# A change to a kernel

A Trainium2 kernel in raw Bass. Each change is traced through the code before it is run; then its result is given, and at the end why.

## The inputs

From the reference program:

~~~python
D_MODEL = 1024
BATCH = 1
SEQ = 512
DEPTH = 1
CTX_LEN = 256
GRID_W = 64
NORM_EPS = 1e-6
RW_HEAD = 64
RW_HEADS = D_MODEL // RW_HEAD
RW_DIM = RW_HEADS * RW_HEAD
RW_DECAY_LORA = 64
RW_AAA_LORA = 64
RW_GATE_LORA = 128
RW_GN_EPS = 64e-5
RW_COLS = 3 * RW_DIM + 2 * RW_DECAY_LORA + 2 * RW_AAA_LORA + RW_GATE_LORA
RW_SPLITS = (RW_DIM, 2 * RW_DIM, 3 * RW_DIM, 3 * RW_DIM + 2 * RW_DECAY_LORA, 3 * RW_DIM + 2 * RW_DECAY_LORA + 2 * RW_AAA_LORA)
SSM_DIM = 2 * D_MODEL
SSM_HEAD = 64
SSM_HEADS = SSM_DIM // SSM_HEAD
SSM_GROUPS = 4
SSM_HPG = SSM_HEADS // SSM_GROUPS
SSM_STATE = 128
SSM_CONV = 5
SSM_CHUNK = 128
SSM_BC = SSM_GROUPS * SSM_STATE
SSM_CONV_DIM = SSM_DIM + 2 * SSM_BC
SSM_COLS = SSM_DIM + SSM_CONV_DIM + 2 * SSM_HEADS
GATE_COLS = 2 * D_MODEL
N_IN = RW_COLS + SSM_COLS + GATE_COLS
IN_SPLITS = (RW_COLS, RW_COLS + SSM_COLS)
N_EXPERTS = 16
EXPERT_FF = 1024
EC_CAPACITY = 2
F32 = jnp.float32
DEPTH_2 = 2
N_MIXERS = 2
N_HGRN_LAYERS = DEPTH_2 // 2
def setup_inputs(seed=0):
    out = dict(first_inputs(seed))
    for name, value in second_inputs(seed + 1).items():
        if name != "x":
            out[name + "_2"] = value
    return out
def setup_inputs(seed=0):
    import zlib
    import numpy as np
    out = dict(_drawn_inputs(seed))
    spreads = {}
    factors = {'norm2_post': 8.0,
     'rw_w2': 3.039,
     'rw_a0': 3.124,
     'rw_ln_w': 6.165,
     'rw_ln_b': 5.531,
     'ssm_conv_b': 2.825,
     'ssm_d': 4.442,
     'ssm_norm': 4.393,
     'ctx_2': 3.279,
     'norm1_g_2': 4.995,
     'norm2_g_2': 2.816,
     'attn_q_gain_2': 8.0,
     'attn_k_gain_2': 8.0,
     'attn_sink_2': 8.0,
     'hgrn_o_gain_2': 8.0,
     'hgrn_lb_logits_2': 6.599,
     'ffn_conv_b_2': 8.0}
    for name, (base, spread) in spreads.items():
        noise = np.random.default_rng([zlib.crc32(name.encode()), seed]).standard_normal(out[name].shape)
        drawn = base * np.exp(spread * noise) if base else spread * noise
        out[name] = jnp.asarray(drawn.astype(out[name].dtype))
    for name, factor in factors.items():
        out[name] = (out[name] * factor).astype(out[name].dtype)
    return out
~~~

## The kernel

This version passes the check below. Parts that the changes do not touch are left out, as marked.

~~~python
from contextlib import ExitStack
import numpy as np
import concourse.bass as bass
from concourse import mybir
F32 = mybir.dt.float32
F32R = mybir.dt.float32r
ALU = mybir.AluOpType
ACT = mybir.ActivationFunctionType
AX = mybir.AxisListType.X
P = 128
BANK = 512
class Stage(ExitStack):
# ... lines 13 to 15 left out
    def sem(self, name):
        self.sems.append(self.nc.alloc_semaphore(name))
        return self.sems[-1]
# ... lines 19 to 27 left out
LAT, CTX = 512, 256
TOK = LAT + CTX
CH = 128
SHIFTED = LAT + 1 + CTX
PADDED = SHIFTED + 2
C_DECAY = float(np.exp(-0.5))
K_T, V_T, XW_T, XA_T, XBC_T, DT_T, R_T, XG_T, Z_T, GATE_T = 0, 8, 16, 17, 18, 42, 43, 51, 52, 68
def rwkv(nc, pt, loras, params, edges, consts, ya):
    w2, a2, g2 = loras
    TILES, LEVELS, RAW = KD, 7, TOK + 3
    ORDER = ((4, 5, 0, 1, 2, 3), (5, 4, 3, 2, 1, 0))
    PIECES = ((0, LAT, 0), (LAT, TOK, 1))
    BA, BR, KA, KR = 0, 24, 40, 64
    with Stage(nc) as ctx:
        def sb(n, shape, dt=F32):
            return ctx.enter_context(nc.sbuf_tensor(f"rw_{n}", shape, dt))
        def sem(n):
            return ctx.sem(f"rw_{n}")
        raw = sb("raw", [P, 3, RAW])
        small = sb("small", [P, 3, TOK])
        rk = sb("rk", [P, 2, TOK])
        val = sb("val", [P, 2, TOK])
        par, col, edge = sb("par", [P, 2, 16]), sb("col", [P, 2, 8]), sb("edge", [P, 8])
        edge_col = sb("edge_col", [P, 4])
        lora_w = sb("lora_w", [P, 2, 3, P])
        ident, blockones, centre = sb("ident", [P, CH]), sb("blockones", [P, CH]), sb("centre", [P, CH])
        tiny = sb("tiny", [P, 4])
        mask_g = sb("mask_g", [P, 2, 4, CH])
        mask_x = sb("mask_x", [P, LEVELS, 3, 64], mybir.dt.uint8)
        keep = sb("keep", [P, 6 * (CH + 1)])
        work = sb("work", [P, 4, 2, 6, CH + 1])
        halves = sb("halves", [P, 2, 2, TOK])
        kk, rstd = sb("kk", [P, TOK]), sb("rstd", [P, TOK])
        bonus = sb("bonus", [P, 2, LAT])
        ar = sb("ar", [P, 2, 6, 2, CH])
        bk = sb("bk", [P, 2, 2, 6, CH])
        mg = sb("mg", [P, 80, CH])
        vt, bkt = sb("vt", [P, 6, CH]), sb("bkt", [P, 6, 2, 2, CH])
        av = sb("av", [P, 2, 6, 2, CH])
        mt, g0 = sb("mt", [P, 4, 2, CH]), sb("g0", [P, 4, 2, CH])
        st, sf = sb("st", [P, 5, 2, CH]), sb("sf", [P, 2, CH])
        fac = sb("fac", [P, 2, 6])
        ys, yq, outp = sb("ys", [P, LAT]), sb("yq", [P, LAT]), sb("outp", [P, LAT])
        big = ctx.enter_context(nc.psum_tensor("rw_big", [P, 8, BANK], F32))
        flat = big[:].rearrange("p b n -> p (b n)")
        sig, run, up, down = (work[:, n] for n in range(4))
        aa, keff = halves[:, 0], halves[:, 1]
        bm, km = bk[:, 0], bk[:, 1]
        wu = bk[:].rearrange("p a d c n -> p (a d c n)").rearrange("p (c d w h k) -> p c d w h k", c=6, d=2, w=2, h=2)
        W_F = 4 * 2 * 6 * (CH + 1)
        H_F = 2 * 2 * TOK
        xs_at, xt_at = 0, 24 * CH
        def work_ap(off, dims):
            return bass.AP(work, off, [[W_F, P]] + dims)
        def split(lv):
            w = 1 << lv
            blocks = [[2 * w, 64 // w]] if w < 64 else []
            return blocks + ([[1, w]] if w > 1 or not blocks else [])
        def packed(lv):
            w = 1 << lv
            blocks = [[w, 64 // w]] if w < 64 else []
            return blocks + ([[1, w]] if w > 1 or not blocks else [])
        def t1_ap(buf, off, dims):
            return bass.AP(halves, buf * 8 * CH + off, [[H_F, P]] + dims)
        def bank(n):
            return big[:, n]
        def bank_ap(n, off, dims):
            return bass.AP(big, n * BANK + off, [[8 * BANK, P]] + dims)
        def slot(kind, d, c, h):
            return kind + d * (12 if kind in (BA, KA) else 8) + 2 * c + h
        T_BANK, X_BANK, XT_BANK, HOP, Y = (0, 1), (2, 3), (4, 5), 6, 7
        UNITS = [(lv, u) for lv in range(LEVELS) for u in range(3)]
        N_UNITS = len(UNITS)
        const_in, edge_in, raw_in, par_in = sem("const_in"), sem("edge_in"), sem("raw_in"), sem("par_in")
        cleared, edge_shifted, edge_done, shifted, centre_done, bonus_done = (sem(n) for n in ("cleared", "edge_shifted", "edge_done", "shifted", "centre_done", "bonus_done"))
# ... lines 103 to 112 stand in the diff
            @block.sync
            def _(sp):
                for dst, src in ((ident[:], consts["ident"]), (blockones[:], consts["blockones"]), (mask_x[:], consts["mask_x"]),
                                 (mask_g[:], consts["mask_g"].rearrange("p d (k n) -> p d k n", k=4)),
                                 (keep[:], consts["keep"].rearrange("p c n -> p (c n)")), (edge[:], edges)):
                    sp.dma_start(dst, src).then_inc(const_in, 16)
                def streams(n, row, count):
                    for a, b, o in PIECES[:count]:
                        yield raw[:, n, a + 1 + o:b + 1 + o], pt[row, :, a:b]
                sp.wait_ge(cleared, 1)
                for n, (row, count) in enumerate(((XW_T, 2), (XA_T, 2), (XG_T, 1))):
                    for dst, src in streams(n, row, count):
                        sp.dma_start(dst, src).then_inc(edge_in, 16)
                for i in range(TILES):
                    if i:
                        sp.wait_ge(shifted, i)
                    else:
                        sp.wait_ge(edge_shifted, 1)
                    for n, (row, count) in enumerate(((R_T, 1), (K_T, 2), (V_T, 2))):
                        for dst, src in streams(n, row + i, count):
                            sp.dma_start(dst, src).then_inc(raw_in, 16)
                    if i >= 2:
                        sp.wait_ge(out_done, i - 1)
                        sp.dma_start(ya[i - 2], outp[:]).then_inc(stored, 16)
                    sp.dma_start(par[:, i % 2], params[i]).then_inc(par_in, 16)
                    for n, w in enumerate((w2, a2, g2)):
                        sp.dma_start(lora_w[:, i % 2, n], w[:, i * P:(i + 1) * P]).then_inc(par_in, 16)
                for i in range(TILES - 2, TILES):
                    sp.wait_ge(out_done, i + 1)
                    sp.dma_start(ya[i], outp[:]).then_inc(stored, 16)
                sp.wait_ge(stored, 16 * TILES)
            @block.gpsimd
            def _(pool):
                pool.memset(raw[:], 0.0)
                pool.memset(tiny[:, 0:1], -1e-12)
                pool.memset(tiny[:, 1:2], 64e-5)
                pool.memset(tiny[:, 2:3], 1e-12)
                pool.drain().then_inc(cleared, 1)
                def weigh_centre(i):
                    s = i % 2
                    mu = par[:, s, 0:6].rearrange("p (n m) -> p n m", m=2)
                    pool.wait_ge(par_in, 64 * i + 64)
                    pool.tensor_tensor(col[:, s, 0:3], mu[:, :, 0], mu[:, :, 1], ALU.add)
                    pool.tensor_scalar(col[:, s, 7:8], par[:, s, 11:12], -1.0, 1.0, ALU.mult, ALU.add)
                    pool.drain()
                    pool.tensor_scalar(col[:, s, 0:3], col[:, s, 0:3], -1.0, 1.0, ALU.mult, ALU.add)
                    pool.drain()
                    pool.wait_ge(raw_in, 80 * i + 80)
                    for n in range(3):
                        for a, b, o in PIECES[:1 + (n > 0)]:
                            last = pool.tensor_scalar(shifted_part(s, n, a, b), raw[:, n, a + 1 + o:b + 1 + o], col[:, s, n:n + 1], None, ALU.mult)
# ... lines 164 to 169 stand in the diff
                    last.then_inc(eye_done, 1)
                    if i + 1 < TILES:
                        pool.wait_ge(bonus_done, i + 1)
                        weigh_centre(i + 1)
            @block.vector
            def _(dve):
                def edges_shift():
                    dve.wait_ge(const_in, 16 * 6)
                    e = edge[:].rearrange("p (n m) -> p n m", m=2)
                    dve.tensor_tensor(edge_col[:, 0:3], e[:, 0:3, 0], e[:, 0:3, 1], ALU.add)
                    dve.scalar_tensor_tensor(centre[:], blockones[:], -1.0 / 64, ident[:], ALU.mult, ALU.add)
                    dve.drain()
                    dve.tensor_scalar(edge_col[:, 0:3], edge_col[:, 0:3], -1.0, 1.0, ALU.mult, ALU.add)
                    dve.drain()
                    dve.wait_ge(edge_in, 16 * 5)
                    pieces = [(n, a, b, o) for n in range(3) for a, b, o in PIECES[:2 - n // 2]]
                    for n, a, b, o in pieces:
                        dve.tensor_scalar(small[:, n, a:b], raw[:, n, a + 1 + o:b + 1 + o], edge_col[:, n:n + 1], None, ALU.mult)
                    for m in range(2):
                        dve.drain()
                        for n, a, b, o in pieces:
                            last = dve.scalar_tensor_tensor(small[:, n, a:b], raw[:, n, a + 2 * m + o:b + 2 * m + o], edge[:, 2 * n + m:2 * n + m + 1],
                                                            small[:, n, a:b], ALU.mult, ALU.add)
                    last.then_inc(edge_shifted, 1)
                def shift_step(i, k):
                    m, q = divmod(k, 5)
                    s, n = i % 2, (q + 1) // 2
                    a, b, o = PIECES[q in (2, 4)]
                    if k == 0:
                        dve.wait_ge(centre_done, i + 1)
                    if k == 5:
                        dve.drain()
                    out = shifted_part(s, n, a, b)
                    step = dve.scalar_tensor_tensor(out, raw[:, n, a + 2 * m + o:b + 2 * m + o], par[:, s, 2 * n + m:2 * n + m + 1], out, ALU.mult, ALU.add)
                    if k == 9:
                        step.then_inc(shifted, 1)
                def hops(i):
                    for n in range(1, 5):
                        for d in range(2):
                            f = fac[:, d, ORDER[d][n]:ORDER[d][n] + 1]
                            dve.scalar_tensor_tensor(sf[:, d], st[:, n - 1, d], f, g0[:, n - 1, d], ALU.mult, ALU.add)
                        dve.drain()
                        dve.wait_ge(hop_ready, 4 * i + n)
                        for d in range(2):
                            f = fac[:, d, ORDER[d][n]:ORDER[d][n] + 1]
                            dve.scalar_tensor_tensor(st[:, n, d], big[:, HOP, (n % 2 * 2 + d) * CH:(n % 2 * 2 + d + 1) * CH], f, sf[:, d], ALU.mult, ALU.add)
                        dve.drain().then_inc(hop_done, 1)
                def readout(i, step):
                    s = i % 2
                    if step == 0:
                        dve.wait_ge(yr_done, i + 1)
                        dve.tensor_tensor(ys[:], bank(HOP), yq[:], ALU.mult).then_inc(cent_used, 1)
                    elif step == 1:
                        dve.drain()
                        dve.tensor_scalar(ys[:], ys[:], par[:, s, 13:14], par[:, s, 14:15], ALU.mult, ALU.add)
                    elif step == 2:
                        dve.wait_ge(bg_ready, i + 1)
                        dve.tensor_tensor(yq[:], bank(HOP), val[:, s, 0:LAT], ALU.mult)
                    elif step == 3:
                        dve.drain()
                        dve.tensor_tensor(ys[:], ys[:], yq[:], ALU.add)
                    else:
                        dve.drain()
                        if i:
                            dve.wait_ge(stored, 16 * i)
                        dve.tensor_tensor(outp[:], bank(Y), ys[:], ALU.mult).then_inc(out_done, 1)
                def prepare(i):
                    s = i % 2
                    dve.memset(sig[:, :, :, 0:1], 0.0)
                    dve.drain()
                    flat_of = lambda t, d: t[:, d].rearrange("p c n -> p (c n)")
                    for d in range(2):
                        dve.wait_ge(sig_done, 2 * i + d + 1)
                        dve.tensor_tensor_scan(flat_of(run, d), keep[:], flat_of(sig, d), 0.0, ALU.mult, ALU.add)
                    dve.drain()
                    for d in range(2):
                        dve.tensor_tensor(sig[:, d], run[:, d], run[:, d, :, 64:65].to_broadcast([P, 6, CH + 1]), ALU.subtract).then_inc(run_ready, 1)
                    for d in range(2):
                        dve.wait_ge(aa_done, 2 * i + d + 1)
# ... lines 249 to 259 stand in the diff
                    if i:
                        dve.wait_ge(y_ready, i)
                    for d in range(2):
# ... lines 263 to 279 stand in the diff
                        for h in range(2):
                            bank_j = bank(2 * d + h)
                            if c < 4:
                                out = bass.AP(mg, slot(BA, d, c, h) * CH, [[80 * CH, P], [40 * CH, 2], [(24 - 4 * d) * CH, 2], [1, CH]])
                                four = "p (a b n) -> p a b n"
                                dve.tensor_tensor(out, bank_j.rearrange(four, a=2, b=2), mask_g[:, d].rearrange("p (a b) n -> p a b n", b=2), ALU.mult).then_inc(g_masked, 1)
                            else:
                                out = bass.AP(mg, slot(BA, d, c, h) * CH, [[80 * CH, P], [40 * CH, 2], [1, CH]])
                                strict = mask_g[:, d].rearrange("p (a b) n -> p a b n", b=2)[:, :, 0]
                                dve.tensor_tensor(out, bank_j[:, 0:2 * CH].rearrange("p (a n) -> p a n", a=2), strict, ALU.mult).then_inc(g_masked, 1)
                def choose(out, data, lv, first):
                    mask = bass.AP(mask_x, lv * 192 + 64 * first, [[LEVELS * 192, P], [64, 2], [0, 4]] + packed(lv))
                    return dve.copy_predicated(out, mask, data)
                def update(i, n):
                    lv, u = UNITS[n]
                    w = 1 << lv
                    xs_out = work_ap(xs_at + u * 4 * CH, [[12 * CH + w, 2], [CH, 4]] + split(lv))
                    xt_out = work_ap(xt_at + u * 4 * CH + w, [[12 * CH - w, 2], [CH, 4]] + split(lv))
                    if u == 0:
                        dve.drain()
                    if lv == 0:
                        dve.wait_ge(t_ready, N_UNITS * i + n + 1)
                        choose(xs_out, bank_ap(T_BANK[n % 2], 0, [[256, 2], [64, 4]] + packed(lv)), lv, 0)
                        straight = bass.AP(mg, slot(BA, 0, 2 * u, 0) * CH + w, [[80 * CH, P], [12 * CH - w, 2], [CH, 4]] + split(lv))
                        choose(xt_out, straight, lv, 1).then_inc(x_updated, 1)
                        return
                    dve.wait_ge(xx_ready, 18 * i + n - 2)
                    if lv < LEVELS - 1:
                        choose(xs_out, bank_ap(X_BANK[n % 2], 0, [[256, 2], [64, 4]] + packed(lv)), lv, 0)
                    choose(xt_out, bank_ap(XT_BANK[n % 2], 0, [[256, 2], [64, 4]] + packed(lv)), lv, 1).then_inc(x_updated, 1)
                def post(i, c, d):
                    k = 2 * c + d
                    n = ORDER[d].index(c)
                    b = bank(2 + k % 4)
                    dve.wait_ge(post_ready, 12 * i + k + 1)
                    if 1 <= n < 5:
                        last = dve.tensor_tensor(mt[:, n - 1, d], b[:, 0:CH], blockones[:], ALU.mult)
                    if c < 4:
                        last = dve.tensor_tensor(ar[:, d, c, 1], b[:, CH:2 * CH], ar[:, d, c, 1], ALU.add)
                    if n < 5:
                        out = g0[:, n - 1, d] if n else st[:, 0, d]
                        last = dve.scalar_tensor_tensor(out, b[:, 2 * CH:3 * CH], fac[:, d, c:c + 1], blockones[:], ALU.mult, ALU.mult)
                    last.then_inc(post_done, 1)
                edges_shift()
                dve.wait_ge(cleared, 1)
                for k in range(10):
                    shift_step(0, k)
                for i in range(TILES):
                    if i:
                        dve.drain()
                        hops(i - 1)
                    prepare(i)
                    for c in range(6):
                        mask_products(i, c)
                        if c == 0:
                            dve.tensor_tensor(bonus[:, i % 2], keff[:, 0, 0:LAT], keff[:, 1, 0:LAT], ALU.add)
                        elif c == 1:
                            dve.scalar_tensor_tensor(bonus[:, i % 2], rk[:, 0, 0:LAT], par[:, i % 2, 12:13], bonus[:, i % 2], ALU.mult, ALU.mult).then_inc(bonus_done, 1)
                        if i and c:
                            readout(i - 1, c - 1)
                        elif not c:
                            dve.drain()
                    dve.wait_ge(eye_done, i + 1)
                    for n in range(N_UNITS):
                        update(i, n)
                        if i + 1 < TILES and 3 <= n < 13:
                            shift_step(i + 1, n - 3)
                    for c in range(6):
                        for d in range(2):
                            post(i, c, d)
                dve.drain()
                hops(TILES - 1)
                for step in range(5):
                    readout(TILES - 1, step)
            @block.scalar
            def _(act):
# ... lines 356 to 369 left out
                def prepare(i):
                    s = i % 2
                    act.wait_ge(shifted, i + 1)
                    act.activation(rstd[:], rk[:, 1], ACT.Square, scale=par[:, s, 10:11]).then_inc(sq_done, 1)
# ... lines 374 to 389 left out
                    for d in range(2):
                        act.wait_ge(run_ready, 2 * i + d + 1)
                        act.activation(up[:, d], sig[:, d], ACT.Exp, scale=-C_DECAY)
                        act.activation(down[:, d], sig[:, d], ACT.Exp, scale=C_DECAY).then_inc(decays_done, 1)
# ... lines 394 to 414 left out
                    act.wait_ge(t_ready, N_UNITS * i + n + 1)
                    if n >= 5:
                        act.wait_ge(xx_ready, 18 * i + n - 4)
                    act.copy(t1_ap(n % 2, 0, [[4 * CH + w, 2], [CH, 4]] + split(lv)),
                             bank_ap(T_BANK[n % 2], 0, [[256, 2], [64, 4]] + packed(lv))).then_inc(t_copied, 1)
                act.wait_ge(cleared, 1)
                act.wait_ge(const_in, 16 * 6)
                for i in range(TILES):
                    act.wait_ge(par_in, 64 * i + 64)
                    prepare(i)
                    for k in range(14):
                        evict_transposed(i, k)
                    for u in range(3):
                        copy_values(i, u)
                    for n in range(3, N_UNITS):
                        copy_t(i, n)
                    act.preload_act_table_set("sigmoid_and_others")
                    for c in range(6):
                        act.wait_ge(wu_ready, 6 * i + c + 1)
                        act.copy(wu[:, c].rearrange("p d w h k -> p (d w h k)"), bank(c % 2)).then_inc(wu_copied, 1)
                act.preload_act_table_set("natural_log_exp_and_others")
                y_copy(TILES - 1)
                y_square(TILES - 1)
                y_rstd(TILES - 1)
            @block.tensor
            def _(pe):
                HALF = ((0, 64), (64, 128))
                def lora(m, i, ready):
                    for a, b, _ in PIECES:
                        for d in range(2):
                            rows = slice(64 * d, 64 * d + 64)
                            last = pe.matmul(flat[:, 1024 * d + a:1024 * d + b], lora_w[rows, i % 2, m], small[rows, m, a:b], start=True, stop=True)
                    last.then_inc(ready, 1)
                def hop(i, n):
                    if n > 1:
                        pe.wait_ge(hop_done, 4 * i + n - 1)
                    for d in range(2):
                        last = pe.matmul(big[:, HOP, (n % 2 * 2 + d) * CH:(n % 2 * 2 + d + 1) * CH], mt[:, n - 1, d], st[:, n - 1, d], start=True, stop=True)
                    last.then_inc(hop_ready, 1)
                def outputs(i):
                    pe.wait_ge(hop_done, 4 * i + 4)
                    for c in range(4):
                        for d in range(2):
                            n = ORDER[d].index(c)
                            last = pe.matmul(big[:, Y, c * CH:(c + 1) * CH], st[:, n - 1, d], ar[:, d, c, 1], start=False, stop=c == 3 and d == 1)
                    last.then_inc(y_ready, 1)
                def centred(i):
                    pe.wait_ge(ys_done, i + 1)
                    pe.matmul(bank(HOP), centre[:], ys[:], start=True, stop=True).then_inc(cent_ready, 1)
                def variance(i):
                    pe.wait_ge(yq_done, i + 1)
                    pe.matmul(bank(Y), blockones[:], yq[:], start=True, stop=True).then_inc(var_ready, 1)
                def bonus_gate(i):
                    pe.wait_ge(cent_used, i + 1)
                    pe.wait_ge(yr_done, i + 1)
                    pe.matmul(bank(HOP), blockones[:], bonus[:, i % 2], start=True, stop=True)
                    pe.matmul(bank(Y), lora_w[:, i % 2, 2], small[:, 2, 0:LAT], start=True, stop=True).then_inc(bg_ready, 1)
                def prepare(i):
                    pe.wait_ge(par_in, 64 * i + 64)
                    if i:
                        pe.wait_ge(wu_copied, 6 * i)
                        pe.wait_ge(post_done, 12 * i)
                    lora(0, i, lw_ready)
                    if i:
                        hop(i - 1, 1)
                    pe.wait_ge(sq_done, i + 1)
                    for a, b, _ in PIECES:
                        last = pe.matmul(flat[:, 4 * BANK + a:4 * BANK + b], blockones[:], rstd[:, a:b], start=True, stop=True)
                    last.then_inc(norm_ready, 1)
                    if i:
                        hop(i - 1, 2)
                        hop(i - 1, 3)
                    pe.wait_ge(sig_done, 2 * i + 2)
                    lora(1, i, la_ready)
                    if i:
# ... lines 490 to 496 stand in the diff
                        pe.wait_ge(tr_copied, 14 * i + k - 1)
                    else:
                        pe.wait_ge(rstd_done, i + 1)
                    if k < 2:
                        sources = [val[:, i % 2, c * CH:(c + 1) * CH] for c in ((0, 1, 2, 3), (4, 5))[k]]
                    else:
                        d, c = divmod(k - 2, 6)
                        sources = [ar[:, d, c, 0], bm[:, d, c], km[:, d, c]]
                    for n, src in enumerate(sources):
                        last = pe.transpose(b[:, n * CH:(n + 1) * CH], src, ident[:])
                    last.then_inc(tr_ready, 1)
                def products(i, c):
                    for d in range(2):
                        if c:
                            pe.wait_ge(g_masked, 24 * i + 4 * c - 2 + 2 * d)
                        else:
                            pe.wait_ge(aa_done, 2 * i + 2)
                        width = 2 * CH if c < 4 else CH
                        for n, src in enumerate((bm, km)):
                            for h in range(2):
                                rows = slice(64 * h, 64 * h + 64)
                                moving = ar[rows, d, c].rearrange("p a n -> p (a n)")[:, 0:width]
                                last = pe.matmul(big[:, 2 * d + h, n * width:(n + 1) * width], src[rows, d, c], moving, start=True, stop=True)
                        last.then_inc(g_ready, 1)
                def matrices(u):
                    return [(d, 2 * u + q, h, (d * 4 + 2 * q + h) * 64) for d in range(2) for q in range(2) for h in range(2)]
                def in_halves(b, q, m, lv):
                    part = big[m[0]:m[1], b, q:q + 64]
                    return part if lv in (0, 6) else part.rearrange("p (x w) -> p x w", w=1 << lv)
                def left(i, n):
                    lv, u = UNITS[n]
                    if n == 0:
                        pe.wait_ge(g_masked, 24 * i + 24)
                        pe.wait_ge(eye_done, i + 1)
                    elif 2 <= n < 5:
                        pe.wait_ge(x_updated, N_UNITS * i + n - 1)
                    elif n >= 5:
                        pe.wait_ge(x_updated, N_UNITS * i + n - 2)
                        pe.wait_ge(t_copied, 18 * i + n - 4)
                    for d, c, h, q in matrices(u):
                        for m in HALF:
                            last = pe.matmul(in_halves(T_BANK[n % 2], q, m, lv), mg[:, slot(BA, d, c, h), m[0]:m[1]],
                                             work_ap(xs_at + ((d * 6 + c) * 2 + h) * CH + (d << lv), split(lv)), start=True, stop=True)
                    last.then_inc(t_ready, 1)
                def right(i, n):
                    lv, u = UNITS[n]
                    if n < 5:
                        pe.wait_ge(pv_copied, 3 * i + 3)
                        pe.wait_ge(tr_copied, 14 * i + 14)
                    else:
                        pe.wait_ge(x_updated, N_UNITS * i + n - 1)
                    pe.wait_ge(t_copied, 18 * i + n - 2)
                    for d, c, h, q in matrices(u):
                        t_at = (d * 4 + 2 * (c % 2) + h) * CH
                        x_at = xt_at + ((d * 6 + c) * 2 + h) * CH
                        for m in HALF:
                            if lv < LEVELS - 1:
                                pe.matmul(in_halves(X_BANK[n % 2], q, m, lv), work_ap(x_at + m[0], [[1, 64]]),
                                          t1_ap(n % 2, t_at + (d << lv), split(lv)), start=True, stop=True)
                        for m in HALF:
                            last = pe.matmul(in_halves(XT_BANK[n % 2], q, m, lv), t1_ap(n % 2, t_at + m[0], [[1, 64]]),
                                             work_ap(x_at + ((1 - d) << lv), split(lv)), start=True, stop=True)
                    last.then_inc(xx_ready, 1)
                def values(i, u):
                    if u == 2:
                        pe.wait_ge(pv_copied, 3 * i + 1)
                    for d, c, h, q in matrices(u):
                        for m in HALF:
                            last = pe.matmul(big[m[0]:m[1], X_BANK[u % 2], q:q + 64], mg[:, slot(KA, d, c, h), m[0]:m[1]], vt[:, c, 64 * h:64 * h + 64], start=True, stop=True)
                    last.then_inc(pv_ready, 1)
                def value_outputs(i):
                    if i:
                        pe.wait_ge(out_done, i)
                    for c in range(4):
                        for d in range(2):
                            for h in range(2):
                                pe.matmul(big[64 * h:64 * h + 64, Y, c * CH:(c + 1) * CH], vt[:, c, 64 * h:64 * h + 64], mg[:, slot(KR, d, c, h)],
                                          start=c == 0 and d == 0, stop=False)
                def solve(i, c):
                    if c >= 2:
                        pe.wait_ge(wu_copied, 6 * i + c - 1)
                    pe.wait_ge(x_updated, N_UNITS * i + 18 + c // 2 + 1)
                    for d in range(2):
                        for h in range(2):
                            for m in HALF:
                                out = bass.AP(big, m[0] * 8 * BANK + (c % 2) * BANK + d * 256 + h * 64, [[8 * BANK, 64], [CH, 2], [1, 64]])
                                last = pe.matmul(out, work_ap(xt_at + ((d * 6 + c) * 2 + h) * CH + m[0], [[1, 64]]),
                                                 av[:, d, c, h].rearrange("p (w k) -> p w k", w=2), start=True, stop=True)
                    last.then_inc(wu_ready, 1)
                def apply(i, c):
                    pe.wait_ge(wu_copied, 6 * i + c + 1)
                    for d in range(2):
                        k, n = 2 * c + d, ORDER[d].index(c)
                        b = 2 + k % 4
                        if k >= 4:
                            pe.wait_ge(post_done, 12 * i + k - 3)
                        else:
                            pe.wait_ge(x_updated, N_UNITS * i + N_UNITS)
                        w_all, u_all = (wu[:, c, d, a].rearrange("p h k -> p (h k)") for a in range(2))
                        if 1 <= n < 5:
                            for m in HALF:
                                last = pe.matmul(big[m[0]:m[1], b, 0:CH], w_all[:, m[0]:m[1]], bkt[:, c, d, 0], start=True, stop=True)
                        if c < 4:
                            for h in range(2):
                                pe.matmul(big[64 * h:64 * h + 64, b, CH:2 * CH], wu[:, c, d, 0, h], mg[:, slot(BR, d, c, h)], start=True, stop=True)
                            for h in range(2):
                                last = pe.matmul(big[64 * h:64 * h + 64, Y, c * CH:(c + 1) * CH], wu[:, c, d, 1, h], mg[:, slot(BR, d, c, h)], start=False, stop=False)
                        if n < 5:
                            for m in HALF:
                                pe.matmul(big[m[0]:m[1], b, 2 * CH:3 * CH], bkt[:, c, d, 1, m[0]:m[1]], vt[:, c], start=True, stop=False)
                            for m in HALF:
                                last = pe.matmul(big[m[0]:m[1], b, 2 * CH:3 * CH], bkt[:, c, d, 0, m[0]:m[1]], u_all, start=False, stop=True)
                        last.then_inc(post_ready, 1)
                pe.wait_ge(const_in, 16 * 6)
                pe.wait_ge(edge_done, 1)
                for i in range(TILES):
# ... lines 613 to 625 stand in the diff
                    for u in range(2):
                        values(i, u)
                    left(i, 2)
                    values(i, 2)
                    value_outputs(i)
                    left(i, 3)
                    for n in range(3, N_UNITS):
                        if n + 1 < N_UNITS:
                            left(i, n + 1)
                        right(i, n)
                    solve(i, 0)
                    for c in range(6):
                        if c < 5:
                            solve(i, c + 1)
                        apply(i, c)
                pe.wait_ge(wu_copied, 6 * TILES)
                pe.wait_ge(post_done, 12 * TILES)
                for n in range(1, 5):
                    hop(TILES - 1, n)
                outputs(TILES - 1)
                centred(TILES - 1)
                variance(TILES - 1)
                bonus_gate(TILES - 1)
ROWS, GRID = 8, 64
CONV = 5
CV_W = LAT + 2 + CTX + 4
CV_OUT = CV_W - 4
GH = 8
def ssm(nc, pt, dt_bias, a_log, d_skip, params, consts, u_out):
    with Stage(nc) as ctx:
        def sb(n, shape, dt=F32):
            return ctx.enter_context(nc.sbuf_tensor(f"ss_{n}", shape, dt))
        def sem(n):
            return ctx.sem(f"ss_{n}")
        NG = 4
        ident, tri, ones, one = sb("ident", [P, CH]), sb("tri", [P, 2, CH]), sb("ones", [P, CH]), sb("one", [P, 1])
        ident_r, mask_r = sb("ident_r", [P, CH], F32R), sb("mask_r", [P, 2, 4, CH], F32R)
        bias, alog, skip = sb("bias", [64, 1]), sb("alog", [P, 64]), sb("skip", [P, 32])
        par = sb("par", [P, NG * 6, 8])
        kinds = sb("kinds", [P, 7, 6, 2, 32])
        nat, raw = sb("nat", [P, 6, LAT]), sb("raw", [P, 6, CV_W])
        xs_c = sb("xs_c", [P, 4, CV_OUT])
        bc = sb("bc", [P, 2, 2, CV_OUT])
        ex = sb("ex", [P, 4, CV_OUT])
        z, ez = sb("z", [P, 4, LAT]), sb("ez", [P, 4, LAT])
        xtok, btok, cbt = sb("xtok", [P, 2, 6 * 512]), sb("btok", [P, 2, 6, CH]), sb("cbt", [P, 2, 4, CH])
        xw, xdt, xs = sb("xw", [P, 2, 512]), sb("xdt", [P, 2, 512]), sb("xs", [P, 2, 512])
        seg = sb("seg", [P, 4, 4, CH])
        h, hf, tmp = sb("h", [P, 2, 2, 512]), sb("hf", [P, 512]), sb("tmp", [P, 2, 512])
        ys = sb("ys", [P, 4, 512])
        dtf = xtok[0:64, 0, 0:3 * TOK].rearrange("p (k t) -> p k t", t=TOK)
        big = ctx.enter_context(nc.psum_tensor("ss_big", [P, 8, 512], F32))
        ROWS_B, INTER, STATE, TR = (4, 5), 6, 7, 7
        DT, DTA, CUM, ECUM, ETOT, WJ, NCUM = range(7)
        ORDER = ([4, 5, 0, 1, 2, 3], [5, 4, 3, 2, 1, 0])
        steps = [(n, d) for n in range(6) for d in range(2)]
        TURNS = 9
        names = ("const_in dt_in dt_ready dt_abs dtt_ready dtt_copied dta_ready cum_ready cums_done kinds_done masks_done pads group_in permuted tap_done conv_done "
                 "sig_done silu_done tr_ready tr_copied xw_done state_ready h_done inter_ready tmp_done row_ready exp_done g_done xdt_done xs_done skip_done "
                 "intra_ready tmp_used ys_copied ty_ready z_in z_sig out_done stored").split()
        S = {n: sem(n) for n in names}
        def heads(ap):
            return ap.rearrange("p (h n) -> p h n", n=64)
        def kind(k, c, d, g):
            return kinds[:, k, c, d, GH * g:GH * g + GH].unsqueeze(2).to_broadcast([P, GH, 64])
        def token_tile(ap, c):
            a = c * CH if c < 4 else LAT + 2 + (c - 4) * CH
            return ap[:, a:a + CH]
        def tile(g, t):
            return xs_c[:, t] if t < 4 else bc[:, g % 2, t - 4]
        def tiles(g, pair):
            return xs_c[:, 2 * pair:2 * pair + 2] if pair < 2 else bc[:, g % 2]
        def ex_tiles(pair):
            return ex[:, 2 * (pair % 2):2 * (pair % 2) + 2]
        def state_no(g, n, d):
# ... lines 701 to 1081 left out
        S = {n: ctx.sem(f"ro_{n}") for n in (
            "loaded logits maxed exped aff_done rows_ready slots_done cols_ready hot_done weighted_done ht_ready ht_copied xe_ready xe_copied sel_ready sel_copied stored").split()}
# ... lines 1084 to 1192 left out
        def sem(n):
            return ctx.sem(f"ex_{n}")
# ... lines 1195 to 1345 left out
        S = {n: ctx.sem(f"at_{n}") for n in (
            "const_in head_in0 head_in1 consts_done squares sums_ready rstd_logs rstd_done vt_copied normed turn_ready cos_done roped shared_done scores maxed exped den_done scaled "
            "pt_ready pt_copied pv_ready o_copied stored0 stored1").split()}
# ... lines 1349 to 1683 left out
def ffn_chain(nc, name, tokens, o_in, w_o, x_in, up, conv, down, x_out, gate_mod, first, second, tail=()):
# ... lines 1685 to 1689 left out
    units = [w_o[c] for c in range(KD)] + [up[c] for c in range(2 * FT)]
    for c in range(KD):
        units += [down[c][:, 0:SPLIT], down[c][:, SPLIT:FT]]
# ... lines 1693 to 1702 left out
        def sem(n):
            return ctx.sem(f"{name}_{n}")
# ... lines 1705 to 2001 left out
        def sem(n):
            return ctx.sem(f"{name}_{n}")
# ... lines 2004 to 2249 left out
        def sem(n):
            return ctx.sem(f"{name}_{n}")
# ... lines 2252 to 2436 left out
def hgrn(nc, hp, lb_logits, gain, consts, out):
    LEVELS = 7
    ORDER = ((4, 5, 0, 1, 2, 3), (5, 4, 3, 2, 1, 0))
    with Stage(nc) as ctx:
        def sb(n, shape, dt=F32):
            return ctx.enter_context(nc.sbuf_tensor(f"hg_{n}", shape, dt))
        def sem(n):
            return ctx.sem(f"hg_{n}")
# ... lines 2445 to 2490 left out
        with nc.Block() as block:
# ... lines 2492 to 2594 left out
            def _(dve):
# ... lines 2596 to 2616 left out
                def decayed(i):
                    s = i % 2
                    chunks = lambda ap: ap.rearrange("p d (c n) -> p d c n", n=CH)
                    dve.wait_ge(exp_done, FILLS * i + 4)
                    dve.tensor_tensor(kd[:, :, 0:4], chunks(kqk[:, s, 0:3:2]), dec[:, s, :, 0:4, 1], ALU.mult)
                    dve.tensor_tensor(kd[:, :, 4:6], chunks(kc[:, s]), dec[:, s, :, 4:6, 1], ALU.mult).then_inc(kd_done, 1)
# ... lines 2623 to 2826 left out
        sem = lambda n: ctx.sem(f"{name}_{n}")
# ... lines 2828 to 2948 left out
FF = 2816
# ... lines 2950 to 2994 left out
def layouts(i):
# ... lines 2996 to 3049 left out
    for n in range(2):
        up = i["ffn_w_up_2"][n].reshape(KD, P, 2, FF // P, P)
        a[f"ffn_w_up_{n}"] = up.transpose(3, 2, 1, 0, 4).reshape(2 * FF // P, P, KD, P)
# ... lines 3053 to 3065 left out
~~~

## The check

Each version is built for the chip and then run in the instruction-level simulator with its race detector on. The run must end, and the outputs must be finite and agree with the reference within bounds. A version can fail by a data race, a semaphore race, a deadlock, NaN or inf, wrong values, a read of memory that it has not written, or a refusal by the build. The simulator fills memory that was never written with NaN and refuses most reads of bytes that still belong to an earlier tile.

## Change 1, to the kernel above

~~~diff
--- before.py
+++ after.py
@@ -103,10 +103,14 @@
         sq_done, lw_ready, sig_done, la_ready, aa_done = (sem(n) for n in ("sq_done", "lw_ready", "sig_done", "la_ready", "aa_done"))
         norm_ready, rstd_done, run_ready, decays_done, ops_ready = (sem(n) for n in ("norm_ready", "rstd_done", "run_ready", "decays_done", "ops_ready"))
         g_ready, g_masked, tr_ready, tr_copied, eye_done = (sem(n) for n in ("g_ready", "g_masked", "tr_ready", "tr_copied", "eye_done"))
+        keff_done, km_done = sem("keff_done"), sem("km_done")
         t_ready, t_copied, xx_ready, x_updated = (sem(n) for n in ("t_ready", "t_copied", "xx_ready", "x_updated"))
         pv_ready, pv_copied, wu_ready, wu_copied, post_ready, post_done = (sem(n) for n in ("pv_ready", "pv_copied", "wu_ready", "wu_copied", "post_ready", "post_done"))
         hop_ready, hop_done, y_ready, ys_done, cent_ready, yq_done = (sem(n) for n in ("hop_ready", "hop_done", "y_ready", "ys_done", "cent_ready", "yq_done"))
         var_ready, yr_done, cent_used, bg_ready, out_done, stored = (sem(n) for n in ("var_ready", "yr_done", "cent_used", "bg_ready", "out_done", "stored"))
+        chunks = lambda ap: ap.rearrange("p (c n) -> p c n", n=CH)
+        def key_decay(d):
+            return (down[:, 0, :, 1:], up[:, 1, :, 0:CH])[d]
         def shifted_part(s, n, a, b):
             return rk[:, n, a:b] if n < 2 else val[:, s, a:b]
         with nc.Block() as block:
@@ -164,6 +168,11 @@
                     last.then_inc(centre_done, 1)
                 weigh_centre(0)
                 for i in range(TILES):
+                    pool.wait_ge(keff_done, i + 1)
+                    for d in range(2):
+                        pool.wait_ge(decays_done, 2 * i + d + 1)
+                        pool.tensor_tensor(km[:, d], chunks(keff[:, d]), key_decay(d), ALU.mult).then_inc(km_done, 1)
+                    pool.drain()
                     pool.wait_ge(ops_ready, 2 * i + 2)
                     for n in range(6):
                         last = pool.tensor_copy(work_ap(n * 8 * CH, [[CH, 8], [1, CH]]), ident[:].unsqueeze(1).to_broadcast([P, 8, CH]))
@@ -249,11 +258,11 @@
                         dve.tensor_scalar(keff[:, d], aa[:, d], par[:, s, 11:12], col[:, s, 7:8], ALU.mult, ALU.add)
                     dve.drain()
                     for d in range(2):
-                        dve.tensor_tensor(keff[:, d], keff[:, d], rk[:, 1], ALU.mult)
+                        last = dve.tensor_tensor(keff[:, d], keff[:, d], rk[:, 1], ALU.mult)
+                    last.then_inc(keff_done, 1)
                     dve.wait_ge(rstd_done, i + 1)
                     dve.scalar_tensor_tensor(kk[:], rk[:, 1], par[:, s, 10:11], rstd[:], ALU.mult, ALU.mult)
                     dve.drain()
-                    chunks = lambda ap: ap.rearrange("p (c n) -> p c n", n=CH)
                     for d in range(2):
                         dve.scalar_tensor_tensor(bm[:, d], chunks(kk[:]), -1.0, chunks(aa[:, d]), ALU.mult, ALU.mult)
                     dve.drain()
@@ -263,17 +272,15 @@
                         dve.wait_ge(decays_done, 2 * i + d + 1)
                         r_e = (up[:, 0, :, 1:], down[:, 1, :, 0:CH])[d]
                         a_e = (up[:, 0, :, 0:CH], down[:, 1, :, 1:])[d]
-                        k_e = (down[:, 0, :, 1:], up[:, 1, :, 0:CH])[d]
                         dve.tensor_tensor(ar[:, d, :, 0], chunks(kk[:]), a_e, ALU.mult)
                         dve.tensor_tensor(ar[:, d, 0:4, 1], chunks(rk[:, 0, 0:LAT]), r_e[:, 0:4], ALU.mult)
-                        dve.tensor_tensor(km[:, d], chunks(keff[:, d]), k_e, ALU.mult)
                         if d == 0:
                             dve.tensor_tensor(fac[:, 0, 0:3], up[:, 0, 0:3, CH], down[:, 0, 1:4, 0], ALU.mult)
                             dve.tensor_tensor(fac[:, 0, 4:5], up[:, 0, 4, CH:], down[:, 0, 5, 0:1], ALU.mult)
                             dve.tensor_tensor(fac[:, 0, 5:6], up[:, 0, 5, CH:], down[:, 0, 0, 0:1], ALU.mult)
                         else:
                             dve.tensor_tensor(fac[:, 1, 1:6], down[:, 1, 1:6, 0], up[:, 1, 0:5, CH], ALU.mult)
-                        dve.tensor_tensor(bm[:, d], bm[:, d], k_e, ALU.mult).then_inc(ops_ready, 1)
+                        dve.tensor_tensor(bm[:, d], bm[:, d], key_decay(d), ALU.mult).then_inc(ops_ready, 1)
                 def mask_products(i, c):
                     for d in range(2):
                         dve.wait_ge(g_ready, 12 * i + 2 * c + d + 1)
@@ -490,7 +497,6 @@
                         hop(i - 1, 4)
                         outputs(i - 1)
                         centred(i - 1)
-                        variance(i - 1)
                 def transposes(i, k):
                     b = bank(4 + k % 2)
                     if k >= 2:
@@ -613,13 +619,17 @@
                     prepare(i)
                     for k in range(8):
                         if k == 2:
+                            if i:
+                                variance(i - 1)
                             pe.wait_ge(ops_ready, 2 * i + 1)
+                            pe.wait_ge(km_done, 2 * i + 1)
                         transposes(i, k)
                     pe.wait_ge(ops_ready, 2 * i + 2)
+                    pe.wait_ge(km_done, 2 * i + 2)
                     for c in range(6):
                         products(i, c)
                         transposes(i, 8 + c)
-                        if i and c == 1:
+                        if i and c == 2:
                             bonus_gate(i - 1)
                     for n in range(2):
                         left(i, n)
~~~

### Trace

1. The diff, hunk by hunk.
 - Names: two semaphores `keff_done`, `km_done`; `chunks` and `key_decay(d)` move to function scope. `key_decay` views `down[:, 0, :, 1:]` and `up[:, 1, :, 0:CH]` in `work`.
 - Pool: per tile i, two multiplications into `km` from `keff` and the decays, then a drain, before the identity copies into `work`.
 - Vector, key factor: the last `keff` multiplication increments `keff_done`; the local `chunks` goes.
 - Vector, operands: the `km` product goes; `bm` uses `key_decay(d)`.
 - Tensor `prepare`: `variance(i - 1)` leaves (bank Y = 7, reads `yq`).
 - Tensor main loop: `variance(i - 1)` stands at k == 2; `km_done` waits at 2i+1 and 2i+2; `bonus_gate(i - 1)` moves from c == 1 to c == 2 (banks 6 and 7).

2. Shapes and legality. `km[:, d]` is [128, 6, 128]. `chunks(keff[:, d])` splits 768 into 6 by 128. `down[:, 0, :, 1:]` takes 128 of 129 columns in six chunks, and so does `up[:, 1, :, 0:CH]`. All three are SBUF fp32 tensors, which Pool may touch; the Trainium skill's GPSIMD page bars only PSUM. The two values of `key_decay` equal the deleted `k_e` and the exponents for each d are unchanged. This section's semaphore names come to 4+6+5+5+5+2+4+6+6+6 = 49, against the 256 on the core, of which some are reserved; what other stages hold is left out.

3. Are the inputs of the Pool product complete? `keff[:, 0]` and `keff[:, 1]` are written by two Vector instructions in one FIFO, and the second carries `last.then_inc(keff_done, 1)`. The Pool wait is i+1: 1 at i=0, 4 at i=3, and i+1 at the last. Nothing on Vector rewrites `keff` afterwards in this tile; the `bonus` line only reads it. The decays: Scalar increments `decays_done` on `down[:, d]`, issued after `up[:, d]`; that queue is strict FIFO. The wait 2i+d+1 covers d=0 and then d=1. Vector uses the same count for its own reads of both.

4. Can the Pool write to `km` overtake an old reader or writer of those bytes? `wu` is the same `bk` storage. In tile i-1 Scalar writes all of `wu`, and `apply(i-1, c)` reads it. Removing the product from behind `dve.wait_ge(y_ready, i)` removes one guard, so another must hold.
 Vector runs `post(i-1, c, d)` for all twelve k before `prepare(i)`, with `dve.wait_ge(post_ready, 12 * i + k + 1)`. At i-1 = 0 the last value is 12.
 Each `post_ready` increment sits on the final matmul of its `apply` turn. For c=3,d=0 (n=5) that is the last `mg[...BR]` product; for c=5,d=1 (n=0) it is the `u_all` product. Matmuls complete in program order, so all reads of `wu` are finished. `keff_done` i+1 is later on Vector, and Pool waits on it.
 The Scalar copies precede these reads through `wu_copied`. Old `km` readers, `products(i-1)` and `transposes(i-1)`, precede them in the Tensor stream. The `y_ready` wait protects `ar`, read by `outputs(i-1)`, and that write stays behind it. The overwrite is ordered.

5. Does anything overwrite what Pool is reading? `up` and `down` lie in `work`. Pool's own identity copies overwrite them, after `pool.drain()` and `ops_ready` 2i+2. The skill's warning about different Q7 cores concerns partitions of another core; here every operand covers the same 128 partitions and a drain stands between.
 Vector's `update` writes `work` only after `dve.wait_ge(eye_done, i + 1)`, later than the drain. The next `sig` memset is later still. Scalar's next `up` and `down` need `run_ready` of tile i+1.
 `halves` holds `keff` and is overwritten by `t1_ap`. The printed copy waits for `t_ready`; its first increment needs `left(i, 0)`, which waits for `eye_done` i+1. The next `aa` write lies in left-out Scalar code, but `la_ready` of tile i+1 comes from Tensor after this tile's `left`. No early overwrite is visible.

6. Are the readers of `km` covered? Transposes k=2..7 have d=0, and the Tensor engine waits for `km_done` 2i+1. The value is 1 at i=0, 7 at i=3. Transposes k=8..13 and `products` come after 2i+2. `bm`, in the same reads, remains under `ops_ready`. Both increments of `km_done` come from Pool alone, and no clear occurs between the waits. The skill says a Pool instruction's increment comes only after all eight cores' writes land.

7. Could the new waits close a cycle? Pool waits for `keff_done`, given by Vector before its `y_ready` wait, and for `decays_done`. Vector issues `run_ready` earlier than `keff_done`. Pool next needs `ops_ready` 2i+2, which Vector gives without waiting on Pool. Vector needs `eye_done` only after six `mask_products`; those need `products`, whose `km_done` has already come by then.
 In the next tile Pool has finished `weigh_centre(i + 1)` before it waits for `keff_done` i+2. Vector's `shift_step(i + 1, 0)` needs exactly that `centre_done`. The wait does not stand in front of it. At i = TILES-1 there is no such call. No cycle here.

8. `variance` moved. New order for i>0: `outputs`, `centred`, transposes 0 and 1, `variance`, then the `ops_ready` wait. Do transposes 0 and 1 wait on something behind the variance? Their wait is `rstd_done` i+1. If Scalar evaluated `y_rstd(i-1)` before publishing `rstd_done`, this would stop. The Scalar lines 374 to 389 and 394 to 414 that would place `y_rstd` are left out, so this part cannot be closed by a line. The printed evictions come after the whole of Scalar `prepare`, and transposes 0 and 1 need no eviction, so if `y_rstd` is in Scalar `prepare` after `rstd_done` there is no block.
 Banks: transposes 0 and 1 write 4 and 5, formerly the norm sums, released by `rstd_done`. Variance writes 7 after `yq_done`. `value_outputs` writes 7 only after `out_done` i. Bank 7 has no new neighbour.

9. `bonus_gate` moved to c=2. Before it, `products(i, 2)` waits for `g_masked` 24i+6 and 24i+8. The latter is mask c=1 complete. Vector then runs `readout` step 0 at c=1, which yields `cent_used` i once `yr_done` i is there; variance was issued long before. Vector's mask c=2 uses products already issued, and step 1 reads only `ys` and `par`. Step 2, which waits for `bg_ready` i, runs at c=3 after mask c=3. That mask needs `products(i, 3)`, issued after the gate, and the gate needs only step 0 and `yr_done`. Thus step 2 is reached.
 Transposes k=10 waits for `tr_copied` 14i+9, supplied by the evictions. `bonus[:, (i-1) % 2]` is not the half that tile i writes. `lora_w` for i-1 is refilled at load i+1, and that is issued after `shifted` i+1, which Vector gives in its update loop, past `readout` steps 2 and 3 and their `bg_ready` wait. That read also holds.

10. Weighing. No certain fault was met. The riskiest new access is Pool's write of `km` over the former `wu`; `dve.wait_ge(post_ready, 12 * i + k + 1)` followed by `last.then_inc(keff_done, 1)` closes it. The remaining doubt is the hidden Scalar order around `y_rstd`, where a hang is the possible failure. The forecast is a pass.

Verdict before the run: it passes the check (chance of passing: 87 in 100).

### Result

The version passed the check.

## Why change 1 passed

A near version failed with a data race:

~~~text
RaceCondition: Single-core race (core 0)
WRITE(rw_work) without proper synchronization with prior op READ(rw_work) which is Pool instruction #61, but this WRITE is only synchronized with Pool instructions through #59.
Prior Instruction I-5480 :  PL TensorTensor wait:S[rw_decays_done]>=2 out=[dt.float32@rw_bk_set+2304:[[3072, 128], [1, 768]]] in=[dt.float32@rw_halves_set+2304:[[3072, 128], [1, 768]], dt.float32@rw_work_set+3870:[[6192, 128], [129, 6], [1, 128]]] op=AluOpType.mult  update:S[rw_km_done]++1
Current Instruction I-5485 :  PL TensorCopy out=[dt.float32@rw_work_set+3072:[[6192, 128], [1, 1024]]] in=[dt.float32@rw_ident_set:[[128, 128], [0, 8], [1, 128]]] 
~~~

From that version to this one:

~~~diff
--- before.py
+++ after.py
@@ -173,4 +173,5 @@
                         pool.wait_ge(decays_done, 2 * i + d + 1)
                         pool.tensor_tensor(km[:, d], chunks(keff[:, d]), key_decay(d), ALU.mult).then_inc(km_done, 1)
+                    pool.drain()
                     pool.wait_ge(ops_ready, 2 * i + 2)
                     for n in range(6):
~~~

The easiest place to break is the Pool engine's new read of the decays. `up` and `down` are parts of `work`, and Pool soon overwrites `work` with `pool.tensor_copy(work_ap(n * 8 * CH, ...))`. The line between them is `pool.drain()`.

The near version lacks only that line. Its message pairs the d = 1 multiplication I-5480, a read from `work` offset 3870, with the copy I-5485, a write of 3072 to 4095. Offset 3870 is `up[:, 1]`: 2 × 1548 + 774. The copy at 3072 is n = 3, so elements 3870 to 3997 of the first chunk overlap, and part of the next chunk.

The wait `ops_ready` 2i+2 does not help: Vector gives it without waiting for `km_done`, so it says nothing about the Pool reads. The rule comes from the message: a Pool write must be synchronized with Pool's own earlier read. The drain supplies this.

The write of `km` over the old `wu` holds as well. All twelve `post_ready` waits of a tile precede the next `keff_done` on Vector. Tensor reads `km` only after `km_done` 2i+1 and 2i+2.

On a chip. No chip run of this version is shown, and a pass in the simulator leaves that open.

The trace in hindsight. The forecast was right. Step 5 decided it: it places `pool.drain()` between the decay reads and the identity copies. Step 10 ranks the `km` write as riskiest, but the near run points to those copies.

Step 9 is false in "issued after `shifted` i+1, which Vector gives in its update loop, past `readout` steps 2 and 3". `shift_step(i, 9)` gives the value i+1 in tile i-1's update loop, before `readout(i-1)`. What protects `lora_w` is `sp.wait_ge(out_done, i - 1)`: at load i+1 it waits for `out_done` i, given by the last step of `readout(i-1)`.

Step 8 rested on left-out Scalar lines; the pass settles that no hang follows there in the simulator.

To carry over. When an operation moves onto the Pool queue, check whether a later Pool instruction overwrites its inputs, and look for a drain or a wait on its own completion between them; a wait on another engine that never waited for it orders nothing.
